# A change to a kernel

A Trainium2 kernel in raw Bass. Each change is traced through the code before it is run; then its result is given, and at the end why.

## The inputs

From the reference program:

~~~python
D_MODEL = 1024
BATCH = 1
SEQ = 256
DEPTH = 1
D_MIX = D_MODEL
MOBA_HEADS = 8
MOBA_HEAD_DIM = 64
MOBA_WIDTH = MOBA_HEADS * MOBA_HEAD_DIM
MOBA_BLOCK = 256
MOBA_TOPK = 3
MOBA_QCHUNK = 128
ROPE_THETA = 500000.0
ROPE_DIM = MOBA_HEAD_DIM // 4
DN_HEADS = 4
DN_KEY_DIM = 128
DN_VAL_DIM = 128
DN_QK_WIDTH = DN_HEADS * DN_KEY_DIM
DN_WIDTH = DN_HEADS * DN_VAL_DIM
DN_CONV = 4
DN_CONV_CH = 2 * DN_QK_WIDTH + DN_WIDTH
DN_CHUNK = 64
IN_SPLITS = (MOBA_WIDTH, MOBA_WIDTH, MOBA_WIDTH, MOBA_WIDTH,
             DN_QK_WIDTH, DN_QK_WIDTH, DN_WIDTH, DN_WIDTH, DN_HEADS, DN_HEADS)
D_IN = sum(IN_SPLITS)
NORM_EPS = 1e-6
NEG_INF = -1e30
kernel_name = "hymba_moba_gated_deltanet_layer"
_drawn_inputs = setup_inputs
def setup_inputs(seed: int = 0) -> dict:
    key = jax.random.key(seed)
    ks = jax.random.split(key, 12)
    f32 = jnp.float32
    nrm = lambda k_, shape: jax.random.normal(k_, shape, f32)
    x = nrm(ks[0], (BATCH, SEQ, D_MODEL))
    c = nrm(ks[1], (BATCH, D_MODEL))
    ada_w = nrm(ks[2], (DEPTH, D_MODEL, 3 * D_MODEL)) * (0.5 * D_MODEL ** -0.5)
    ada_b = 0.01 * nrm(ks[3], (DEPTH, 3 * D_MODEL))
    pre_norm_w = 1.0 + 0.02 * nrm(ks[4], (DEPTH, D_MODEL))
    post_norm_w = 1.0 + 0.02 * nrm(ks[5], (DEPTH, D_MODEL))
    w_in = nrm(ks[6], (DEPTH, D_MODEL, D_IN)) * D_MODEL ** -0.5
    conv_w = nrm(ks[7], (DEPTH, DN_CONV, DN_CONV_CH)) * DN_CONV ** -0.5
    a_log = jnp.log(jax.random.uniform(ks[8], (DEPTH, DN_HEADS), f32, 1.0, 16.0))
    dt = jnp.exp(jax.random.uniform(ks[9], (DEPTH, DN_HEADS), f32, math.log(0.001), math.log(0.1)))
    dt_bias = dt + jnp.log(-jnp.expm1(-dt))
    dn_norm_w = 1.0 + 0.02 * nrm(ks[10], (DEPTH, DN_VAL_DIM))
    w_out = nrm(ks[11], (DEPTH, D_MIX, D_MODEL)) * D_MIX ** -0.5
    return {"x": x, "c": c, "ada_w": ada_w, "ada_b": ada_b, "pre_norm_w": pre_norm_w,
            "post_norm_w": post_norm_w, "w_in": w_in, "conv_w": conv_w, "a_log": a_log,
            "dt_bias": dt_bias, "dn_norm_w": dn_norm_w, "w_out": w_out}
def setup_inputs(seed=0):
    import zlib
    import numpy as np
    out = dict(_drawn_inputs(seed))
    spreads = {}
    factors = {'ada_b': 4.716, 'pre_norm_w': 6.122, 'post_norm_w': 22.603, 'dn_norm_w': 27.97}
    for name, (base, spread) in spreads.items():
        noise = np.random.default_rng([zlib.crc32(name.encode()), seed]).standard_normal(out[name].shape)
        drawn = base * np.exp(spread * noise) if base else spread * noise
        out[name] = __import__('jax').numpy.asarray(drawn.astype(out[name].dtype))
    for name, factor in factors.items():
        out[name] = (out[name] * factor).astype(out[name].dtype)
    return out
~~~

## The kernel

This version passes the check below. Parts that the changes do not touch are left out, as marked.

~~~python
from contextlib import ExitStack
import numpy as np
import concourse.bass as bass
from concourse import mybir
F32 = mybir.dt.float32
F32R = mybir.dt.float32r
ACT = mybir.ActivationFunctionType
ALU = mybir.AluOpType
AX = mybir.AxisListType
P = 128
D = 1024
S = 256
NT = S // P
NK = D // P
# ... lines 15 to 19 left out
NCH = S // CHUNK
EPS = 1e-6
NTH = NT * DH
# ... lines 23 to 29 stand in the diff
C_ID, C_IC, C_COS, C_SIN, C_TRI, C_CHK, C_MA, C_MQ, C_CM, C_LV = 0, 128, 192, 448, 704, 832, 960, 1024, 1088, 1344
NCONST = C_LV + LEVELS * HALF
UNIT = 1024
RAW = 5
SPL = 4
N1 = 2 * NK
N2 = 20
N3 = NK
HQ = 3 * DW // 2
GROUPS = [MQ, MK, MG, MV, MQ + 256, MK + 256, MV + 256, MG + 256, DZ, DZ + 256]
def build(nc, x, c, ada_w, ada_b, pre_w, post_w, w_in, conv_w, a_log, dt_bias, dnw, w_out, const, out):
    with ExitStack() as ctx:
        def sb(name, shape, dt=F32, into=ctx):
            return into.enter_context(nc.sbuf_tensor(name, shape, dt))
        def sem(name):
            return ctx.enter_context(nc.semaphore(name))
        bank = [ctx.enter_context(nc.psum_tensor(f"bank{b}", [P, 512], F32)) for b in range(8)]
        cst = sb("cst", [P, NCONST])
        ident = cst[:, C_ID:C_ID + P]
        pcol = sb("pcol", [P, NROWS])
        convh = sb("convh", [P, 4 * NQKV])
        dnwh = sb("dnwh", [P, 1])
        scale1 = sb("scale1", [P, NK])
        ones = sb("ones", [P, P])
        epsc = sb("epsc", [P, 2])
        sml = sb("sml", [P, 64])
        dab = sb("dab", [P, 8])
        mod_a = sb("mod_a", [P, NK])
        mod_b = sb("mod_b", [P, NK])
# ... lines 59 to 66 left out
        wba = sb("wba", [P, NK, 8])
        wbs = sb("wbs", [P, NK, 16], F32R)
        baT = sb("baT", [16, S])
        hhi = sb("hhi", [P, NK, S], F32R)
        hlo = sb("hlo", [P, NK, S], F32R)
        raw = sb("raw", [P, RAW, UNIT])
        whi = sb("whi", [P, SPL, UNIT], F32R)
# ... lines 74 to 80 stand in the diff
        gm = sb("gm", [P, 4, S])
        gz = sb("gz", [P, 4, S])
        stg = sb("stg", [P, 2, 512])
        with ExitStack() as e:
            ada0 = sb("ada0", [P, NK, 512], into=e)
        with ExitStack() as e:
            xres = sb("xres", [P, NT, D], into=e)
            outb = sb("outb", [P, NT, D], into=e)
# ... lines 89 to 95 stand in the diff
        sb("hold_qkvs", [P, NQKV * S + 1024])
        rot = sb("rot", [P, 3, 512])
        pr, pT = sb("pr", [P, 2, 384]), sb("pT", [P, 2, 384])
        with ExitStack() as e:
            xs = sb("xs", [P, NT, D], into=e)
            xT = xs[:, :, :].rearrange("p t (k s) -> p (t k) s", s=S)
            xn = sb("xn", [P, NT, D], into=e)
            ada1 = sb("ada1", [P, NK, 512], into=e)
            early = sb("early", [P, 2, UNIT], into=e)
            cv = sb("cv", [P, NQKV, S], into=e)
# ... lines 106 to 114 left out
        with ExitStack() as e:
            sq = sb("sq", [P, 4, 512], into=e)
        wT, vnew = th_array("wT"), kw
# ... lines 118 to 137 stand in the diff
        wba_hi, wba_split, baT_ready, baT_copied, ba_ready, ba_abs, ba_ln, g_done, cum_ready, cum_copied, qtok_ready, sq_summed, lsq_done, cols_done, ecol_done = map(
            sem, ("wba_hi", "wba_split", "baT_ready", "baT_copied", "ba_ready", "ba_abs", "ba_ln", "g_done", "cum_ready", "cum_copied", "qtok_ready", "sq_summed", "lsq_done", "cols_done",
                  "ecol_done"))
        rows_ready, rows_exp, row_sums, dec_done, kk_ready, a_done, ktok_ready, ktok_used, vtok_ready, vtok_used, qd_done = map(
            sem, ("rows_ready", "rows_exp", "row_sums", "dec_done", "kk_ready", "a_done", "ktok_ready", "ktok_used",
                  "vtok_ready", "vtok_used", "qd_done"))
        z_ready, z_masked, turned, ti_done, x_ready, t_done, wT_ready, wT_copied = map(
            sem, ("z_ready", "z_masked", "turned", "ti_done", "x_ready", "t_done", "wT_ready", "wT_copied"))
        vnew_ready, vnew_copied, state_ready, state_done, o_ready, osq_done, oss_done, ostd_done, on_done = map(
            sem, ("vnew_ready", "vnew_copied", "state_ready", "state_done", "o_ready", "osq_done", "oss_done", "ostd_done",
                  "on_done"))
        oT_ready, odn_done, odn_hi, odn_split = map(sem, ("oT_ready", "odn_done", "odn_hi", "odn_split"))
        shuffled, times_sin, rope_done, v_copied, gtanh_done, gate_done = map(
            sem, ("shuffled", "times_sin", "rope_done", "v_copied", "gtanh_done", "gate_done"))
        s_ready, nmax_done, p_done, pn_done, pT_ready, pT_copied, pv_ready, oa_done, oa_hi, oa_split = map(
            sem, ("s_ready", "nmax_done", "p_done", "pn_done", "pT_ready", "pT_copied", "pv_ready", "oa_done", "oa_hi",
                  "oa_split"))
        gate_acc, gate_ready, gp_done, y_ready, ysq_done, ysum_done, ygate_done, ystd_done, y_done = map(
            sem, ("gate_acc", "gate_ready", "gp_done", "y_ready", "ysq_done", "ysum_done", "ygate_done", "ystd_done", "y_done"))
# ... lines 157 to 177 left out
        def two(b):
            return bank[b][:, :].rearrange("p (a s) -> p a s", a=2)
# ... lines 180 to 187 left out
        def rows_of(c):
            return slice(c * CHUNK, (c + 1) * CHUNK)
        def ident_of(c):
            return ident[rows_of(c), rows_of(c)]
        def over_cols(ap):
            return ap.unsqueeze(2).to_broadcast([P, DH, P])
        BULK, ATT, YB = [7, 0], [1, 6], [[7, 0], [1, 6]]
        GQK = {0: (qT, 0), 1: (kT, 0), 4: (qT, 2), 5: (kT, 2)}
        GV = {3: 0, 6: 1}
        GG = {2: (gm, 0), 7: (gm, 2), 8: (gz, 0), 9: (gz, 2)}
# ... lines 198 to 204 stand in the diff
        def bank_of_group(u):
            return BULK[u % 2]
        def low_part(n):
            if n in DVE_LO:
                return dve_lo_done, sum(u <= n for u in DVE_LO)
            return lo_done, n + 1 - sum(u <= n for u in DVE_LO)
# ... lines 211 to 217 left out
                return (unit_done, N1 - 2 + j // 2 + 1) if j % 2 == 0 else (group_ready, j // 2 + 1)
            return unit_done, N1 - 2 + N2 // 2 + j - N2 + 1
# ... lines 220 to 238 stand in the diff
                elif n >= N1 + RAW:
                    sp.wait_ge(*low_part(n - RAW))
                if n < N1:
                    k, hf = n // 2, n % 2
                    src, dst = w_in[0, k * P:(k + 1) * P, DQ + hf * HQ:DQ + (hf + 1) * HQ], raw_u(n)
                elif n < N1 + N2:
                    u, hf = (n - N1) // 2, (n - N1) % 2
                    src = w_in[0, hf * 4 * P:(hf + 1) * 4 * P, GROUPS[u]:GROUPS[u] + 256].rearrange("(k p) n -> p k n", p=P)
                    dst = raw_u(n).rearrange("p (k n) -> p k n", k=4)
                else:
                    k = n - N1 - N2
                    src, dst = w_out[0, k * P:(k + 1) * P, :], raw_u(n)
# ... lines 251 to 263 stand in the diff
                sp.dma_start(dab[:, 0:4], dt_bias[0].partition_broadcast(P)).then_inc(dab_loaded, 16)
                sp.dma_start(dab[:, 4:8], a_log[0].partition_broadcast(P)).then_inc(dab_loaded, 16)
                sp.dma_start(wba[:, :, :], w_in[0, :, DBA:DBA + 8].rearrange("(k p) n -> p k n", p=P)).then_inc(wba_loaded, 16)
            def load_gate_bias():
                sp.wait_ge(pool_init, 1)
                sp.dma_start(accg[0:1, :], ada_b[:, 2 * D:3 * D]).then_inc(gbias_loaded, 16)
            def load_last():
# ... lines 271 to 297 stand in the diff
            load_constants()
            load_unit(19)
# ... lines 300 to 327 left out
            for t in range(NT):
                for hf in range(2):
                    sp.wait_ge(y_done, 2 * t + hf + 1)
                    sp.dma_start(out[0, t * P:(t + 1) * P, hf * 512:(hf + 1) * 512],
                                 outb[:, t, hf * 512:(hf + 1) * 512]).then_inc(stored, 16)
            sp.wait_ge(stored, 16 * 2 * NT)
        @block.gpsimd
        def _(pool):
            pool.memset(accg[:, :], 0.0).then_inc(pool_init, 1)
            def lo(n):
# ... lines 338 to 344 stand in the diff
                pool.wait_ge(const_loaded, 16)
                pool.wait_ge(shuffled, r + 1)
                if r >= 1:
                    pool.wait_ge(rope_done, r)
                pool.tensor_tensor(rot[:, 1, :].rearrange("p (a s) -> p a s", a=2), rot[:, 0, :].rearrange("p (a s) -> p a s", a=2),
                                   cst[:, C_SIN:C_SIN + S].unsqueeze(1).to_broadcast([P, 2, S]), ALU.mult).then_inc(times_sin, 1)
            lo(0)
            lo(1)
            lo(3)
            lo(4)
            lo(5)
            lo(6)
            lo(7)
# ... lines 358 to 397 left out
        def _(act):
            steps = [0]
            def link(ins):
                steps[0] += 1
                ins.then_inc(act_step, 1)
                act.wait_ge(act_step, steps[0])
            def hi(n):
                act.wait_ge(*loaded(n))
                if n >= SPL:
                    act.wait_ge(*used_up(n - SPL))
# ... lines 408 to 436 stand in the diff
            def baT_copy():
                act.wait_ge(baT_ready, 1)
                act.activation(baT[:, :], bank[6][0:16, 0:S], ACT.Copy).then_inc(baT_copied, 1)
            def taps(m):
                act.wait_ge(qkv_ready, m + 1)
                for i in (PAIRS[m], PAIRS[m] + 1):
                    act.activation(cv[:, i, :], bank[i // 2][:, (i % 2) * S:(i % 2 + 1) * S], ACT.Copy,
                                   scale=convh[:, 3 * NQKV + i:3 * NQKV + i + 1]).then_inc(tap_done, 1)
            def conv_tanh(m):
# ... lines 446 to 449 left out
                act.activation(th[:, m % 2, :].rearrange("p (a s) -> p a s", a=2), cv[:, i:i + 2, :], ACT.Tanh).then_inc(ctanh_done, 1)
            def squares(j):
                act.wait_ge((ktok_ready, qtok_ready)[j // 2], j % 2 + 1)
                act.activation(sq[:, j, :], bank[(2, 3, 6, 1)[j]][:, :], ACT.Square).then_inc(sq_done, 1)
# ... lines 454 to 487 left out
            def probs(m):
# ... lines 489 to 491 left out
                for e in range(2):
                    for qt in range(NT):
                        i, o, w = 2 * (2 * m + e) + qt, qt * P, (qt + 1) * P
                        act.activation(pr[:, e, o:o + w], bank[ATT[e]][:, o:o + w], ACT.Exp, scale=AD ** -0.5,
                                       bias=stat[:, 16 + i:17 + i], accum_out=stat[:, 32 + i:33 + i]).then_inc(p_done, 1)
# ... lines 497 to 513 left out
            def vnew_copy(n):
                act.wait_ge(vnew_ready, n + 1)
                r = slice((n % 2) * CHUNK, (n % 2 + 1) * CHUNK)
                act.activation(heads(vnew, n // 2)[r], four(2)[r], ACT.Copy).then_inc(vnew_copied, 1)
            def o_norm(t):
                act.wait_ge(o_ready, t + 1)
                act.wait_ge(gate_done, 4)
                act.activation(th[:, t, :], bank[4 + t][:, :], ACT.Square).then_inc(osq_done, 1)
                act.wait_ge(oss_done, t + 1)
                act.activation(stat[:, 56 + 4 * t:60 + 4 * t], stat[:, 48 + 4 * t:52 + 4 * t], ACT.Sqrt, scale=1.0 / DK,
                               bias=epsc[:, 0:1]).then_inc(ostd_done, 1)
            def dn_hi(t):
                act.wait_ge(odn_done, t + 1)
                act.activation(ohi[:, 4:8, t * P:(t + 1) * P], stg[:, t, :].rearrange("p (h s) -> p h s", h=4), ACT.Copy).then_inc(odn_hi, 1)
            def y_norm(t):
                act.wait_ge(oss_done, 2)
                for hf in range(2):
                    act.wait_ge(y_ready, 1 if t == 0 else 2 + hf)
                    if t >= 1 and hf == 0:
                        act.wait_ge(ysq_done, 2 * t)
                    act.activation(th[:, hf, :], bank[YB[t][hf]][:, :], ACT.Square,
# ... lines 535 to 567 stand in the diff
            taps(0)
            hi(17)
# ... lines 570 to 657 left out
        def _(dve):
            steps = [0]
            def link(ins):
# ... lines 661 to 683 stand in the diff
            def lo(n):
                dve.wait_ge(hi_done, n + 1)
                dve.tensor_tensor(split_u(wlo, n), raw_u(n), split_u(whi, n).bitcast(F32), ALU.subtract).then_inc(dve_lo_done, 1)
            def x_rstd():
# ... lines 688 to 701 stand in the diff
                        link(dve.scalar_tensor_tensor(a, w, c_k, a, ALU.mult, ALU.add))
# ... lines 703 to 714 stand in the diff
                    dve.wait_ge(tap_done, 2 * m + 2)
                    for j in range(1, 4):
                        w = convh[:, (3 - j) * NQKV + i:(3 - j) * NQKV + i + 1]
                        ins = dve.scalar_tensor_tensor(cv[:, i, j:], b[:, 0:S - j], w, cv[:, i, j:], ALU.mult, ALU.add)
                        if j < 3 or i == PAIRS[m]:
                            link(ins)
                ins.then_inc(conv_done, 1)
            def conv_silu(m):
                i = PAIRS[m]
                dve.wait_ge(ctanh_done, m + 1)
                dve.scalar_tensor_tensor(qkvs[:, i:i + 2, :], th[:, m % 2, :].rearrange("p (a s) -> p a s", a=2), 1.0, cv[:, i:i + 2, :],
                                         ALU.add, ALU.mult).then_inc(silu_done, 1)
# ... lines 727 to 839 left out
            def gated_heads(m):
# ... lines 841 to 844 left out
                dve.scalar_tensor_tensor(stg[:, m % 2, 0:S], bank[1][:, 0:S], 0.5, gm[:, m, :], ALU.mult, ALU.mult).then_inc(oa_done, 1)
            def heads_lo(m):
                dve.wait_ge(oa_hi, m + 1)
                dve.tensor_tensor(olo[:, m, :], stg[:, m % 2, 0:S], ohi[:, m, :].bitcast(F32), ALU.subtract).then_inc(oa_split, 1)
            def gate_sums(i, k0, k1):
                if i == 0 and k0 == 0:
                    dve.wait_ge(gbias_loaded, 16)
# ... lines 852 to 858 stand in the diff
            def gate_rows(i):
                dve.wait_ge(gate_ready, i + 1)
                dve.wait_ge(postw_loaded, 16)
                dve.tensor_tensor(accg[:, i * 512:(i + 1) * 512], bank[6][:, :], outb[:, 0, i * 512:(i + 1) * 512], ALU.mult).then_inc(gp_done, 1)
# ... lines 863 to 873 left out
            def o_sums(t):
                dve.wait_ge(osq_done, t + 1)
                dve.tensor_reduce(stat[:, 48 + 4 * t:52 + 4 * t], th[:, t, :].rearrange("p (h j) -> p h j", h=4), AX.X, ALU.add).then_inc(oss_done, 1)
# ... lines 877 to 882 left out
            def o_gate(t):
                dve.wait_ge(oT_ready, t + 1)
                dve.wait_ge(oa_split, 4)
                dve.scalar_tensor_tensor(stg[:, t, :].rearrange("p (h s) -> p h s", h=4), four(4 + t), dnwh[:, :], gz[:, :, t * P:(t + 1) * P],
                                         ALU.mult, ALU.mult).then_inc(odn_done, 1)
            def dn_lo(t):
                dve.wait_ge(odn_hi, t + 1)
                dve.tensor_tensor(olo[:, 4:8, t * P:(t + 1) * P], stg[:, t, :].rearrange("p (h s) -> p h s", h=4),
                                  ohi[:, 4:8, t * P:(t + 1) * P].bitcast(F32), ALU.subtract).then_inc(odn_split, 1)
            def finish(t):
                dve.wait_ge(ysq_done, 2 * t + 2)
                dve.tensor_tensor(sml[:, 44 + t:45 + t], sml[:, 40 + 2 * t:41 + 2 * t], sml[:, 41 + 2 * t:42 + 2 * t], ALU.add).then_inc(ysum_done, 1)
                dve.wait_ge(gp_done, 2)
                dve.wait_ge(xres_loaded, 16)
                o = [outb[:, t, hf * 512:(hf + 1) * 512] for hf in range(2)]
                for hf in range(2):
                    dve.tensor_tensor(o[hf], bank[YB[t][hf]][:, :], accg[:, hf * 512:(hf + 1) * 512], ALU.mult).then_inc(ygate_done, 1)
                dve.wait_ge(ystd_done, t + 1)
                link(dve.reciprocal(sml[:, 48 + t:49 + t], sml[:, 46 + t:47 + t]))
                dve.wait_ge(ygate_done, 2 * t + 2)
# ... lines 903 to 928 stand in the diff
            conv(2)
            conv(3)
# ... lines 931 to 1024 left out
        def _(pe):
            def three(out, a, b, ia, ib, start, stop, skip=False):
                pe.matmul(out, a[0][ia], b[0][ib], start=start, stop=False, skip_group_check=skip)
# ... lines 1028 to 1051 stand in the diff
            def qkv_unit_tile(k, i):
                n, o = 2 * k + i // 6, (i % 6) * P
                return three(bank[i // 2][:, (i % 2) * S:(i % 2 + 1) * S], w_parts, h_parts,
                             (slice(None), n % SPL, slice(o, o + P)), (slice(None), k, slice(None)),
# ... lines 1056 to 1070 stand in the diff
                    qkv_unit_tile(k, i)
# ... lines 1072 to 1079 stand in the diff
                ins.then_inc(baT_ready, 1)
            def ba_turn():
                pe.wait_ge(baT_copied, 1)
                for t in range(NT):
                    ins = pe.transpose(bank[6][:, S + 16 * t:S + 16 * t + 16], baT[:, t * P:(t + 1) * P], ident[0:16, 0:16])
                ins.then_inc(ba_ready, 1)
            def half(j):
                u, n = j // 2, N1 + j
# ... lines 1088 to 1094 stand in the diff
                        pe.wait_ge(rope_done, ROPES.index(u - 2) + 1)
                    elif u - 2 in GV:
                        pe.wait_ge(v_copied, VS.index(u - 2) + 1)
# ... lines 1098 to 1100 left out
                for kk in range(4):
                    k = 4 * (j % 2) + kk
                    for i in range(2):
                        out = bank[b][:, i * S:(i + 1) * S]
# ... lines 1105 to 1217 left out
            def u_products(t):
# ... lines 1219 to 1223 left out
                for h in range(DH):
                    i = t * DH + h
                    for c in range(2):
                        r = rows_of(c)
                        ins = pe.matmul(four(2)[r, h, :], tt[r, i, :], vb[r, i, :], start=(h == 0), stop=(t == 0 and h == DH - 1),
                                        skip_group_check=True)
                if t == 0:
                    ins.then_inc(vnew_ready, 1)
            def vnew_products(n):
# ... lines 1233 to 1236 left out
                for h in range(DH):
                    i = t * DH + h
                    ins = pe.matmul(four(2)[r, h, :], wT[:, i, r], state[:, (n - 1) % 2, h, :], start=False, stop=(h == DH - 1),
                                    skip_group_check=True)
# ... lines 1241 to 1251 left out
            def qk_products(t):
                pe.wait_ge(a_done, 4)
                pe.wait_ge(vnew_copied, 2 * t + 2)
                for h in range(DH):
                    i = t * DH + h
                    for c in range(2):
                        r = rows_of(c)
                        ins = pe.matmul(four(4 + t)[r, h, :], qkd[r, i, :], vnew[r, i, :], start=(t == 0 and h == 0), stop=(t == 1 and h == DH - 1),
                                        skip_group_check=True)
# ... lines 1261 to 1320 left out
            def y_products(k, t):
# ... lines 1322 to 1333 left out
                for hf in range(2):
                    ins = three(bank[YB[t][hf]][:, :], o_parts, w_parts, (slice(None), k, slice(t * P, (t + 1) * P)),
                                (slice(None), n % SPL, slice(hf * 512, (hf + 1) * 512)), start=(k == 0), stop=(k == NK - 1))
                if k == NK - 1:
# ... lines 1338 to 1367 stand in the diff
            half(1)
            ba_turn()
# ... lines 1370 to 1520 left out
~~~

## The check

Each version is built for the chip and then run in the instruction-level simulator with its race detector on. The run must end, and the outputs must be finite and agree with the reference within bounds. A version can fail by a data race, a semaphore race, a deadlock, NaN or inf, wrong values, a read of memory that it has not written, or a refusal by the build. The simulator fills memory that was never written with NaN and refuses most reads of bytes that still belong to an earlier tile.

## Change 1, to the kernel above

~~~diff
--- before.py
+++ after.py
@@ -23,7 +23,7 @@
 MQ, MK, MV, MG = 0, AW, 2 * AW, 3 * AW
 DQ, DZ, DBA = 4 * AW, 4 * AW + 3 * DW, 4 * AW + 4 * DW
 NQKV = 3 * DW // P
-R_C, R_SHIFT, R_SCALE, R_PRE, R_DNW, R_CONV = 0, 8, 16, 24, 32, 33
+R_SHIFT, R_SCALE, R_PRE, R_DNW, R_CONV = 0, 8, 16, 24, 25
 NROWS = R_CONV + 4 * NQKV
 LEVELS = 6
 HALF = CHUNK // 2
@@ -74,7 +74,7 @@
         wlo = sb("wlo", [P, SPL, UNIT], F32R)
         accg = sb("accg", [P, D])
         th = sb("th", [P, 2, 512])
-        prow = th[:, 0, 0:P]
+        prow, crow = th[:, 0, 0:P], th[:, 1, 0:P]
         qT = sb("qT", [P, 4, S])
         kT = sb("kT", [P, 4, S])
         vt = sb("vt", [P, NT, AW])
@@ -89,7 +89,7 @@
         sb("hold_ada0", [P, NK * 512])
         with ExitStack() as e:
             qkvs = sb("qkvs", [P, NQKV, S], into=e)
-            acc = sb("acc", [P, 2, 512], into=e)
+            acc = sb("acc", [P, 2, 256], into=e)
         with ExitStack() as e:
             ohi = sb("ohi", [P, NK, S], F32R, into=e)
             olo = sb("olo", [P, NK, S], F32R, into=e)
@@ -118,20 +118,22 @@
         state = sb("state", [P, 2, DH, P])
         on = sb("on", [P, DH, P])
         ada = [ada0, ada1]
-        prow_loaded, ident_loaded, const_loaded, dab_loaded, wba_loaded = map(
-            sem, ("prow_loaded", "ident_loaded", "const_loaded", "dab_loaded", "wba_loaded"))
+        c_loaded, prow_loaded, ident_loaded, const_loaded, dab_loaded, wba_loaded = map(
+            sem, ("c_loaded", "prow_loaded", "ident_loaded", "const_loaded", "dab_loaded", "wba_loaded"))
         gbias_loaded, postw_loaded, xres_loaded, stored = map(sem, ("gbias_loaded", "postw_loaded", "xres_loaded", "stored"))
         x_loaded = [sem(f"x_loaded{t}") for t in range(NT)]
-        ada_loaded = [[sem(f"ada_loaded{s}{h}") for h in range(NK)] for s in range(2)]
+        ada_loaded = [[sem(f"ada_loaded{s}{h}") for h in range(2)] for s in range(4)]
+        gate_loaded = [sem(f"gate_loaded{h}") for h in range(2)]
+        xT_done = [sem(f"xT_done{b}") for b in range(4)]
         raw_loaded = [sem(f"raw_loaded{s}") for s in range(RAW)]
         early_loaded = [sem(f"early_loaded{n}") for n in range(RAW, N1)]
         dve_step, act_step = sem("dve_step"), sem("act_step")
-        pool_init, tt_init, dve_init, prow_turned, pcol_done, c_tanh, sc_done, xms_done, xstd_done, xrstd_done, xn_done, xT_ready, xT_done, expa_done = map(
-            sem, ("pool_init", "tt_init", "dve_init", "prow_turned", "pcol_done", "c_tanh", "sc_done", "xms_done", "xstd_done",
-                  "xrstd_done", "xn_done", "xT_ready",
-                  "xT_done", "expa_done"))
-        acc_done, mod_ready, mod_sum, mod_read, h_done, hhi_done, hlo_done = map(
-            sem, ("acc_done", "mod_ready", "mod_sum", "mod_read", "h_done", "hhi_done", "hlo_done"))
+        ones_set, pool_init, tt_init, dve_init, c_turned, prow_turned, pcol_done, c_tanh, sc_done = map(
+            sem, ("ones_set", "pool_init", "tt_init", "dve_init", "c_turned", "prow_turned", "pcol_done", "c_tanh", "sc_done"))
+        xms0_done, xms1_done, xstd_done, xrstd_done, xn0_done, xn1_done, xT_ready, expa_done = map(
+            sem, ("xms0_done", "xms1_done", "xstd_done", "xrstd_done", "xn0_done", "xn1_done", "xT_ready", "expa_done"))
+        acc_done, mod_ready, direct_done, mod_read, h_done, hhi_done, hlo_done = map(
+            sem, ("acc_done", "mod_ready", "direct_done", "mod_read", "h_done", "hhi_done", "hlo_done"))
         hi_done, lo_done, dve_lo_done, unit_done, group_ready = map(sem, ("hi_done", "lo_done", "dve_lo_done", "unit_done", "group_ready"))
         qkv_ready, tap_done, conv_done, ctanh_done, silu_done, sq_done = map(
             sem, ("qkv_ready", "tap_done", "conv_done", "ctanh_done", "silu_done", "sq_done"))
@@ -198,7 +200,11 @@
         ROPES, VS, GATES = sorted(GQK), sorted(GV), sorted(GG)
         QKV_ORDER = [4, 5, 6, 7, 0, 1, 2, 3, 8, 9, 10, 11]
         PAIRS = QKV_ORDER[::2]
-        DVE_K = (6, 8, 8, 8)
+        DVE_K = (4, 8, 8, 8, 8, 8, 8, 8)
+        def ada_piece(q):
+            return ada[q % 2][:, :, q // 2 % 2 * 256:q // 2 % 2 * 256 + 256]
+        def ada_ready(q, k):
+            return ada_loaded[q % 4][k // 4], 32 * (q // 4 + 1)
         def mod_bank(q):
             return 7 if q == 0 else 6 + q % 2
         DVE_LO = (2, 38, 40)
@@ -220,19 +226,25 @@
         block = ctx.enter_context(nc.Block())
         @block.sync
         def _(sp):
-            for r0, n, src in ((R_C, 8, c.rearrange("a (r p) -> (a r) p", p=P)),
-                               (R_SHIFT, 16, ada_b[:, 0:2 * D].rearrange("a (r p) -> (a r) p", p=P)),
-                               (R_PRE, 8, pre_w.rearrange("a (r p) -> (a r) p", p=P)),
-                               (R_DNW, 1, dnw),
-                               (R_CONV, 4 * NQKV, conv_w.rearrange("a j (i p) -> (a j i) p", p=P))):
-                sp.dma_start(prow[r0:r0 + n, :], src).then_inc(prow_loaded, 16)
-            sp.dma_start(cst[:, 0:C_COS], const[:, 0:C_COS]).then_inc(ident_loaded, 16)
+            def load_c():
+                sp.dma_start(crow[0:8, :], c.rearrange("a (r p) -> (a r) p", p=P)).then_inc(c_loaded, 16)
+                sp.dma_start(cst[:, 0:C_COS], const[:, 0:C_COS]).then_inc(ident_loaded, 16)
+            def load_rows():
+                for r0, n, src in ((R_SHIFT, 16, ada_b[:, 0:2 * D].rearrange("a (r p) -> (a r) p", p=P)),
+                                   (R_PRE, 8, pre_w.rearrange("a (r p) -> (a r) p", p=P)),
+                                   (R_DNW, 1, dnw),
+                                   (R_CONV, 4 * NQKV, conv_w.rearrange("a j (i p) -> (a j i) p", p=P))):
+                    sp.dma_start(prow[r0:r0 + n, :], src).then_inc(prow_loaded, 16)
             def load_ada(q):
-                if q >= 2:
-                    sp.wait_ge(mod_ready, q - 1)
-                for k in range(NK):
-                    src = ada_w[0, k * P:(k + 1) * P, 0:2 * D].rearrange("p (a n) -> p a n", a=2)[:, :, q * 256:(q + 1) * 256]
-                    sp.dma_start(ada[q % 2][:, k, :].rearrange("p (a n) -> p a n", a=2), src).then_inc(ada_loaded[q % 2][k], 16)
+                if q >= 4:
+                    sp.wait_ge(acc_done, q - 3)
+                if q == 4:
+                    sp.wait_ge(direct_done, NK - DVE_K[0])
+                for hf in range(2):
+                    for a in range(2):
+                        src = ada_w[0, 4 * hf * P:(4 * hf + 4) * P, a * D + q * P:a * D + (q + 1) * P]
+                        sp.dma_start(ada_piece(q)[:, 4 * hf:4 * hf + 4, a * P:(a + 1) * P],
+                                     src.rearrange("(k p) n -> p k n", p=P)).then_inc(ada_loaded[q % 4][hf], 16)
             def load_unit(n):
                 if N1 <= n < N1 + RAW:
                     sp.wait_ge(*low_part(n - N1))
@@ -251,13 +263,13 @@
                 sp.dma_start(dst, src).then_inc(loaded(n)[0], 16)
             def load_gate(i):
                 if i == 0:
-                    sp.wait_ge(acc_done, 3)
+                    sp.wait_ge(acc_done, NK)
                 else:
                     sp.wait_ge(gate_acc, NK)
                 for hf in range(2):
                     src = ada_w[0, 4 * hf * P:(4 * hf + 4) * P, 2 * D + i * 512:2 * D + (i + 1) * 512]
                     sp.dma_start(ada0[:, 4 * hf:4 * hf + 4, :],
-                                 src.rearrange("(k p) n -> p k n", p=P)).then_inc(ada_loaded[0][4 * hf], 16)
+                                 src.rearrange("(k p) n -> p k n", p=P)).then_inc(gate_loaded[hf], 16)
             def load_constants():
                 sp.dma_start(cst[:, C_COS:], const[:, C_COS:]).then_inc(const_loaded, 16)
             def load_gates():
@@ -271,27 +283,33 @@
                 sp.wait_ge(gate_acc, 2 * NK)
                 sp.dma_start(outb[:, 0, :], post_w[0].partition_broadcast(P)).then_inc(postw_loaded, 16)
                 sp.dma_start(xres[:, :, :], x[0].rearrange("(t p) n -> p t n", p=P)).then_inc(xres_loaded, 16)
+            load_c()
+            load_rows()
             load_ada(0)
+            load_unit(0)
             load_unit(1)
-            load_unit(0)
+            load_ada(1)
+            load_unit(2)
+            load_unit(3)
+            load_ada(2)
+            load_unit(4)
             load_unit(5)
-            load_ada(1)
-            load_unit(4)
-            load_unit(3)
-            load_unit(2)
+            load_ada(3)
             load_unit(6)
-            load_ada(2)
+            load_unit(7)
+            load_ada(4)
+            load_unit(8)
             load_unit(9)
-            load_unit(8)
-            load_unit(7)
-            load_ada(3)
+            load_ada(5)
+            load_unit(10)
             load_unit(11)
+            load_ada(6)
+            load_unit(12)
+            load_unit(13)
+            load_ada(7)
+            load_unit(14)
+            load_unit(15)
             load_gate_bias()
-            load_unit(10)
-            load_unit(15)
-            load_unit(12)
-            load_unit(14)
-            load_unit(13)
             load_unit(17)
             load_gates()
             load_unit(16)
@@ -338,7 +356,7 @@
                 pool.wait_ge(hi_done, n + 1)
                 pool.tensor_tensor(split_u(wlo, n), raw_u(n), split_u(whi, n).bitcast(F32), ALU.subtract).then_inc(lo_done, 1)
             def start_inverse():
-                pool.wait_ge(hlo_done, 4)
+                pool.wait_ge(hlo_done, NK)
                 pool.wait_ge(ident_loaded, 16)
                 pool.tensor_copy(tt[:, :, :], cst[:, C_IC:C_IC + CHUNK].unsqueeze(1).to_broadcast([P, NTH, CHUNK])).then_inc(tt_init, 1)
             def rope_sin(r):
@@ -408,29 +426,32 @@
                 act.activation(split_u(whi, n), raw_u(n), ACT.Copy).then_inc(hi_done, 1)
             for t in range(NT):
                 act.dma_start(xs[:, t, :], x[0, t * P:(t + 1) * P, :]).then_inc(x_loaded[t], 16)
-            for t in range(NT):
-                act.wait_ge(x_loaded[t], 16)
-                act.activation(xn[:, t, :], xs[:, t, :], ACT.Square, accum_out=sml[:, 16 + t:17 + t]).then_inc(xms_done, 1)
-            act.wait_ge(pcol_done, 1)
-            act.activation(sml[:, 0:8], pcol[:, R_C:R_C + 8], ACT.Tanh, scale=0.5).then_inc(c_tanh, 1)
-            act.wait_ge(xms_done, 2)
-            act.wait_ge(dve_init, 1)
-            act.activation(sml[:, 18:20], sml[:, 16:18], ACT.Sqrt, scale=1.0 / D, bias=epsc[:, 0:1]).then_inc(xstd_done, 1)
-            act.wait_ge(xrstd_done, 1)
-            for t in range(NT):
-                act.activation(xn[:, t, :], xs[:, t, :], ACT.Copy, scale=sml[:, 20 + t:21 + t]).then_inc(xn_done, 1)
+            def c_tanh_():
+                act.wait_ge(c_turned, 1)
+                act.activation(sml[:, 0:8], bank[5][:, 0:8], ACT.Tanh, scale=0.5).then_inc(c_tanh, 1)
+            def x_square():
+                act.wait_ge(dve_init, 1)
+                act.activation(sml[:, 22:23], epsc[:, 0:1], ACT.Sqrt)
+                act.wait_ge(x_loaded[1], 16)
+                act.activation(xn[:, 1, :], xs[:, 1, :], ACT.Square, accum_out=sml[:, 17:18]).then_inc(xms1_done, 1)
+            def x_std():
+                act.wait_ge(xms0_done, 1)
+                act.wait_ge(xms1_done, 1)
+                act.activation(sml[:, 18:20], sml[:, 16:18], ACT.Sqrt, scale=1.0 / D, bias=epsc[:, 0:1]).then_inc(xstd_done, 1)
+            def x_scale():
+                act.wait_ge(xrstd_done, 1)
+                act.activation(xn[:, 0, :], xs[:, 0, :], ACT.Copy, scale=sml[:, 20:21]).then_inc(xn0_done, 1)
             def xT_copy(b):
                 act.wait_ge(xT_ready, b + 1)
-                act.activation(xT[:, 2 * b:2 * b + 2, :], two(b), ACT.Copy).then_inc(xT_done, 1)
+                act.activation(xT[:, 2 * b:2 * b + 2, :], two(b), ACT.Copy).then_inc(xT_done[b], 1)
             def modulated(q):
                 act.wait_ge(mod_read, q + 1)
-                act.wait_ge(xT_done, q + 1)
-                for k in (2 * q, 2 * q + 1):
-                    act.activation(two(6 + q % 2)[:, k % 2, :], xT[:, k, :], ACT.Identity, scale=mod_a[:, k:k + 1],
-                                   bias=mod_b[:, k:k + 1]).then_inc(h_done, 1)
+                act.wait_ge(xT_done[q // 2], 1)
+                act.activation(bank[6 + q % 2][:, 0:S], xT[:, q, :], ACT.Identity, scale=mod_a[:, q:q + 1],
+                               bias=mod_b[:, q:q + 1]).then_inc(h_done, 1)
             def h_hi(q):
-                act.wait_ge(h_done, 2 * q + 2)
-                act.activation(hhi[:, 2 * q:2 * q + 2, :], two(6 + q % 2), ACT.Copy).then_inc(hhi_done, 1)
+                act.wait_ge(h_done, q + 1)
+                act.activation(hhi[:, q, :], bank[6 + q % 2][:, 0:S], ACT.Copy).then_inc(hhi_done, 1)
             def ba_hi():
                 act.wait_ge(wba_loaded, 16)
                 act.activation(wbs[:, :, 0:8], wba[:, :, :], ACT.Copy).then_inc(wba_hi, 1)
@@ -535,33 +556,43 @@
                                    accum_out=sml[:, 40 + 2 * t + hf:41 + 2 * t + hf]).then_inc(ysq_done, 1)
                 act.wait_ge(ysum_done, t + 1)
                 act.activation(sml[:, 46 + t:47 + t], sml[:, 44 + t:45 + t], ACT.Sqrt, scale=1.0 / D, bias=epsc[:, 0:1]).then_inc(ystd_done, 1)
+            c_tanh_()
+            x_square()
+            x_std()
+            x_scale()
+            xT_copy(0)
             hi(0)
-            xT_copy(0)
             modulated(0)
             h_hi(0)
             xT_copy(1)
-            xT_copy(2)
             hi(1)
-            xT_copy(3)
             hi(2)
+            modulated(1)
+            h_hi(1)
             hi(3)
             hi(4)
+            modulated(2)
+            h_hi(2)
             hi(5)
-            modulated(1)
-            h_hi(1)
             hi(6)
+            modulated(3)
+            h_hi(3)
             hi(7)
             hi(8)
-            modulated(2)
-            h_hi(2)
+            modulated(4)
+            h_hi(4)
             hi(9)
             hi(10)
+            modulated(5)
+            h_hi(5)
             hi(11)
             hi(12)
-            modulated(3)
-            h_hi(3)
+            modulated(6)
+            h_hi(6)
             hi(13)
             hi(14)
+            modulated(7)
+            h_hi(7)
             ba_hi()
             hi(15)
             hi(16)
@@ -661,23 +692,35 @@
                 steps[0] += 1
                 ins.then_inc(dve_step, 1)
                 dve.wait_ge(dve_step, steps[0])
-            dve.memset(ones[:, :], 1.0)
+            dve.memset(ones[:, :], 1.0).then_inc(ones_set, 1)
             dve.memset(epsc[:, 0:1], EPS)
             dve.memset(epsc[:, 1:2], DK * EPS).then_inc(dve_init, 1)
-            dve.wait_ge(prow_turned, 1)
-            dve.tensor_copy(pcol[:, :], bank[7][:, 0:NROWS]).then_inc(pcol_done, 1)
-            dve.wait_ge(pcol_done, 1)
-            dve.tensor_scalar(convh[:, :], pcol[:, R_CONV:], 0.5, None, ALU.mult)
-            dve.tensor_scalar(dnwh[:, :], pcol[:, R_DNW:R_DNW + 1], 0.5, None, ALU.mult)
-            dve.tensor_scalar(scale1[:, :], pcol[:, R_SCALE:R_SCALE + 8], 1.0, None, ALU.add)
-            dve.wait_ge(c_tanh, 1)
-            link(dve.scalar_tensor_tensor(sml[:, 8:16], sml[:, 0:8], 1.0, pcol[:, R_C:R_C + 8], ALU.add, ALU.mult))
-            dve.tensor_scalar(sml[:, 24:32], sml[:, 8:16], 0.5, None, ALU.mult).then_inc(sc_done, 1)
-            dve.wait_ge(sc_done, 1)
+            def c_silu():
+                dve.wait_ge(c_tanh, 1)
+                link(dve.scalar_tensor_tensor(sml[:, 8:16], sml[:, 0:8], 1.0, bank[5][:, 0:8], ALU.add, ALU.mult))
+                dve.tensor_scalar(sml[:, 24:32], sml[:, 8:16], 0.5, None, ALU.mult).then_inc(sc_done, 1)
+                dve.wait_ge(sc_done, 1)
+            def x_square():
+                dve.wait_ge(x_loaded[0], 16)
+                dve.tensor_tensor_reduce(xn[:, 0, :], xs[:, 0, :], xs[:, 0, :], 1.0, 0.0, ALU.mult, ALU.add, sml[:, 16:17]).then_inc(xms0_done, 1)
+            def columns_in():
+                dve.wait_ge(prow_turned, 1)
+                dve.tensor_copy(pcol[:, :], bank[4][:, 0:NROWS]).then_inc(pcol_done, 1)
+                dve.wait_ge(pcol_done, 1)
+                link(dve.tensor_scalar(scale1[:, :], pcol[:, R_SCALE:R_SCALE + 8], 1.0, None, ALU.add))
+            def column_halves():
+                dve.wait_ge(pcol_done, 1)
+                dve.tensor_scalar(convh[:, :], pcol[:, R_CONV:], 0.5, None, ALU.mult)
+                dve.tensor_scalar(dnwh[:, :], pcol[:, R_DNW:R_DNW + 1], 0.5, None, ALU.mult)
+            def x_scale():
+                dve.wait_ge(xrstd_done, 1)
+                dve.tensor_scalar(xn[:, 1, :], xs[:, 1, :], sml[:, 21:22], None, ALU.mult).then_inc(xn1_done, 1)
+            def xT_move(b):
+                dve.wait_ge(xT_ready, b + 1)
+                dve.tensor_copy(xT[:, 2 * b:2 * b + 2, :], two(b)).then_inc(xT_done[b], 1)
             def h_lo(q):
                 dve.wait_ge(hhi_done, q + 1)
-                k2 = slice(2 * q, 2 * q + 2)
-                dve.tensor_tensor(hlo[:, k2, :], two(6 + q % 2), hhi[:, k2, :].bitcast(F32), ALU.subtract).then_inc(hlo_done, 1)
+                dve.tensor_tensor(hlo[:, q, :], bank[6 + q % 2][:, 0:S], hhi[:, q, :].bitcast(F32), ALU.subtract).then_inc(hlo_done, 1)
             def ba_lo():
                 dve.wait_ge(wba_hi, 1)
                 dve.tensor_tensor(wbs[:, :, 8:16], wba[:, :, :], wbs[:, :, 0:8].bitcast(F32), ALU.subtract).then_inc(wba_split, 1)
@@ -688,14 +731,15 @@
                 dve.wait_ge(xstd_done, 1)
                 dve.reciprocal(sml[:, 20:22], sml[:, 18:20]).then_inc(xrstd_done, 1)
             def mod_sums(q, k0, k1):
-                a = bank[6 + q % 2][:, :]
+                a = bank[6 + q % 2][:, 0:256]
                 if q == 1 and k0 == 0:
                     dve.wait_ge(mod_read, 1)
                 if q >= 2 and k0 == 0:
                     dve.wait_ge(hlo_done, q - 1)
                 for k in range(k0, k1):
-                    w, c_k = ada[q % 2][:, k, :], sml[:, 24 + k:25 + k]
-                    dve.wait_ge(ada_loaded[q % 2][k], 16 * (q // 2 + 1))
+                    w, c_k = ada_piece(q)[:, k, :], sml[:, 24 + k:25 + k]
+                    if k == k0:
+                        dve.wait_ge(*ada_ready(q, k))
                     if k == 0:
                         link(dve.tensor_scalar(a, w, c_k, None, ALU.mult))
                     elif k < DVE_K[q] - 1:
@@ -703,12 +747,13 @@
                     else:
                         dve.scalar_tensor_tensor(acc[:, q % 2, :], w, c_k, a, ALU.mult, ALU.add).then_inc(acc_done, 1)
             def modulate(q):
-                k2, b = slice(2 * q, 2 * q + 2), bank[mod_bank(q)]
+                b = bank[mod_bank(q)]
                 dve.wait_ge(mod_ready, q + 1)
-                dve.tensor_tensor(b[:, 4:6], b[:, 2:4], scale1[:, k2], ALU.add).then_inc(mod_sum, 1)
-                dve.tensor_tensor(mod_b[:, k2], b[:, 0:2], pcol[:, R_SHIFT + 2 * q:R_SHIFT + 2 * q + 2], ALU.add)
-                dve.wait_ge(mod_sum, q + 1)
-                dve.tensor_tensor(mod_a[:, k2], b[:, 4:6], pcol[:, R_PRE + 2 * q:R_PRE + 2 * q + 2], ALU.mult).then_inc(mod_read, 1)
+                if q == 0:
+                    dve.wait_ge(direct_done, NK - DVE_K[0])
+                dve.tensor_tensor(mod_b[:, q:q + 1], b[:, 0:1], pcol[:, R_SHIFT + q:R_SHIFT + q + 1], ALU.add)
+                dve.scalar_tensor_tensor(mod_a[:, q:q + 1], b[:, 1:2], scale1[:, q:q + 1], pcol[:, R_PRE + q:R_PRE + q + 1],
+                                         ALU.add, ALU.mult).then_inc(mod_read, 1)
             def conv(m):
                 for i in (PAIRS[m], PAIRS[m] + 1):
                     b = bank[i // 2][:, (i % 2) * S:(i % 2 + 1) * S]
@@ -852,7 +897,7 @@
                 a = accg[:, i * 512:(i + 1) * 512]
                 for k in range(k0, k1):
                     if k % 4 == 0:
-                        dve.wait_ge(ada_loaded[0][k], 32 + 16 * (i + 1))
+                        dve.wait_ge(gate_loaded[k // 4], 16 * (i + 1))
                     if k > 0:
                         dve.wait_ge(gate_acc, NK * i + k)
                     dve.scalar_tensor_tensor(a, ada0[:, k, :], sml[:, 24 + k:25 + k], a, ALU.mult, ALU.add).then_inc(gate_acc, 1)
@@ -903,26 +948,45 @@
                 for hf in range(2):
                     dve.scalar_tensor_tensor(o[hf], o[hf], sml[:, 48 + t:49 + t], xres[:, t, hf * 512:(hf + 1) * 512],
                                              ALU.mult, ALU.add).then_inc(y_done, 1)
-            mod_sums(0, 0, 2)
+            c_silu()
+            x_square()
+            mod_sums(0, 0, 4)
             x_rstd()
-            mod_sums(0, 2, 6)
+            x_scale()
+            columns_in()
             modulate(0)
-            mod_sums(1, 0, 2)
+            xT_move(2)
+            xT_move(3)
             h_lo(0)
-            mod_sums(1, 2, 8)
-            lo(2)
-            mod_sums(2, 0, 2)
+            column_halves()
+            mod_sums(1, 0, 4)
+            mod_sums(1, 4, 8)
             modulate(1)
-            mod_sums(2, 2, 4)
             h_lo(1)
+            mod_sums(2, 0, 4)
             mod_sums(2, 4, 8)
-            mod_sums(3, 0, 2)
             modulate(2)
-            mod_sums(3, 2, 4)
             h_lo(2)
+            mod_sums(3, 0, 4)
             mod_sums(3, 4, 8)
             modulate(3)
             h_lo(3)
+            mod_sums(4, 0, 4)
+            mod_sums(4, 4, 8)
+            modulate(4)
+            h_lo(4)
+            mod_sums(5, 0, 4)
+            mod_sums(5, 4, 8)
+            modulate(5)
+            h_lo(5)
+            mod_sums(6, 0, 4)
+            mod_sums(6, 4, 8)
+            modulate(6)
+            h_lo(6)
+            mod_sums(7, 0, 4)
+            mod_sums(7, 4, 8)
+            modulate(7)
+            h_lo(7)
             ba_lo()
             conv(0)
             conv(1)
@@ -1028,24 +1092,34 @@
                 pe.matmul(out, a[1][ia], b[0][ib], start=False, stop=False, skip_group_check=skip)
                 return pe.matmul(out, a[0][ia], b[1][ib], start=False, stop=stop, skip_group_check=skip)
             w_parts, h_parts, o_parts = (whi, wlo), (hhi, hlo), (ohi, olo)
-            pe.wait_ge(prow_loaded, 16 * 5)
-            pe.wait_ge(ident_loaded, 16)
-            pe.transpose(bank[7][:, 0:NROWS], prow[0:NROWS, :], ident[0:NROWS, 0:NROWS]).then_inc(prow_turned, 1)
+            def busy(b, n):
+                pe.wait_ge(ones_set, 1)
+                for _ in range(n):
+                    pe.matmul(bank[b][:, 0:256], ones[:, :], ones[:, 0:1].to_broadcast([P, 256]), start=True, stop=True)
+            def c_turn():
+                pe.wait_ge(c_loaded, 16)
+                pe.wait_ge(ident_loaded, 16)
+                pe.transpose(bank[5][:, 0:8], crow[0:8, :], ident[0:8, 0:8]).then_inc(c_turned, 1)
+            def prow_turn():
+                pe.wait_ge(prow_loaded, 16 * 4)
+                pe.transpose(bank[4][:, 0:NROWS], prow[0:NROWS, :], ident[0:NROWS, 0:NROWS]).then_inc(prow_turned, 1)
             def x_turn(b):
-                pe.wait_ge(xn_done, NT)
+                pe.wait_ge(xn0_done, 1)
+                pe.wait_ge(xn1_done, 1)
                 for k in (2 * b, 2 * b + 1):
                     for t in range(NT):
                         ins = pe.transpose(bank[b][:, (k % 2) * S + t * P:(k % 2) * S + (t + 1) * P], xn[:, t, k * P:(k + 1) * P], ident)
                 ins.then_inc(xT_ready, 1)
             def mod_direct(k):
                 pe.wait_ge(sc_done, 1)
-                pe.wait_ge(ada_loaded[0][k], 16)
-                for i in range(4):
-                    pe.matmul(bank[7][:, i:i + 1], ada[0][:, k, i * P:(i + 1) * P], sml[:, 24 + k:25 + k], start=(k == DVE_K[0] and i == 0),
-                              stop=False, skip_group_check=True)
+                pe.wait_ge(*ada_ready(0, k))
+                for i in range(2):
+                    ins = pe.matmul(bank[7][:, i:i + 1], ada_piece(0)[:, k, i * P:(i + 1) * P], sml[:, 24 + k:25 + k],
+                                    start=(k == DVE_K[0] and i == 0), stop=False, skip_group_check=True)
+                ins.then_inc(direct_done, 1)
             def mod(q):
                 pe.wait_ge(acc_done, q + 1)
-                for i in range(4):
+                for i in range(2):
                     ins = pe.matmul(bank[mod_bank(q)][:, i:i + 1], acc[:, q % 2, i * P:(i + 1) * P], ones[:, 0:1],
                                     start=(q > 0), stop=True, skip_group_check=(q == 0))
                 ins.then_inc(mod_ready, 1)
@@ -1056,15 +1130,19 @@
                              start=(k == 0 and i % 2 == 0), stop=(k == NK - 1), skip=True)
             def qkv_products(n):
                 k = n // 2
-                pe.wait_ge(hlo_done, k // 2 + 1)
+                pe.wait_ge(hlo_done, k + 1)
                 if k == 0:
-                    pe.wait_ge(xT_done, 3 if n == 0 else 4)
+                    for b in range(3 * (n % 2), min(4, 3 * (n % 2) + 3)):
+                        pe.wait_ge(xT_done[b], 1)
+                    if n == 1:
+                        pe.wait_ge(pcol_done, 1)
                 pe.wait_ge(*low_part(n))
                 for i in range(6 * (n % 2), 6 * (n % 2) + 6):
                     ins = qkv_unit_tile(k, i)
                 ins.then_inc(unit_done, 1)
             def last_qkv_products():
                 k = NK - 1
+                pe.wait_ge(hlo_done, NK)
                 pe.wait_ge(*low_part(2 * k))
                 pe.wait_ge(*low_part(2 * k + 1))
                 for m, i in enumerate(PAIRS):
@@ -1072,8 +1150,8 @@
                     qkv_unit_tile(k, i + 1).then_inc(qkv_ready, 1)
             def ba():
                 pe.wait_ge(wba_split, 1)
-                pe.wait_ge(hlo_done, 4)
-                pe.wait_ge(mod_read, 4)
+                pe.wait_ge(hlo_done, NK)
+                pe.wait_ge(mod_read, NK)
                 for k in range(NK):
                     pe.matmul(bank[6][0:16, 0:S], wbs[:, k, :], hhi[:, k, :], start=(k == 0), stop=False, skip_group_check=True)
                     ins = pe.matmul(bank[6][0:8, 0:S], wbs[:, k, 0:8], hlo[:, k, :], start=False, stop=(k == NK - 1), skip_group_check=True)
@@ -1088,7 +1166,7 @@
                 b = bank_of_group(u)
                 if j % 2 == 0:
                     if u == 0:
-                        pe.wait_ge(hlo_done, 4)
+                        pe.wait_ge(hlo_done, NK)
                     elif u == 1:
                         pe.wait_ge(conv_done, 3)
                     elif u - 2 in GQK:
@@ -1338,30 +1416,41 @@
                     ins.then_inc(y_ready, 1)
                 elif t == NT - 1:
                     ins.then_inc(unit_done, 1)
-            mod_direct(6)
-            mod_direct(7)
+            busy(3, 5)
+            c_turn()
+            busy(3, 9)
+            prow_turn()
             x_turn(0)
-            mod(0)
             x_turn(1)
             x_turn(2)
             x_turn(3)
+            mod_direct(4)
+            mod_direct(5)
+            mod_direct(6)
+            mod_direct(7)
+            mod(0)
+            busy(5, 3)
             qkv_products(0)
             qkv_products(1)
             mod(1)
             qkv_products(2)
             qkv_products(3)
+            mod(2)
             qkv_products(4)
             qkv_products(5)
-            mod(2)
+            mod(3)
             qkv_products(6)
             qkv_products(7)
+            mod(4)
             qkv_products(8)
             qkv_products(9)
-            mod(3)
+            mod(5)
             qkv_products(10)
             qkv_products(11)
+            mod(6)
             qkv_products(12)
             qkv_products(13)
+            mod(7)
             last_qkv_products()
             ba()
             half(0)
~~~

### Trace

1. Hunks in order.
- R_ constants: R_C is dropped, so NROWS = 25 + 48 = 73.
- `crow` aliases `th[:, 1, 0:P]`; `acc` shrinks to [P, 2, 256].
- Semaphores: `xT_done` becomes a list; `c_loaded`, `gate_loaded`, `direct_done`, `ones_set` and others are new.
- `DVE_K` gets 8 entries; `ada_piece` and `ada_ready` are added.
- SP: loads are split into eight ada pieces and reordered.
- Pool: `start_inverse` waits for `NK`.
- ACT: the x statistics are split with DVE, and there are eight modulations.
- DVE: new helpers, and a new opening sequence that no longer holds `lo(2)`.
- PE: `busy`, `c_turn`, `prow_turn`, two-column `mod`, new waits and a new order.

2. c path. SP writes `crow[0:8]` and raises `c_loaded` to 16. PE waits for it and for `ident_loaded`, then transposes to bank 5. ACT waits `c_turned` 1 and reads bank 5; DVE reads bank 5 after `c_tanh` 1. The two readers are therefore ordered. `busy(5, 3)` follows `mod(0)`, which waits for `acc_done` 1. DVE raises that after the c_silu reads, closed by `pe.wait_ge(acc_done, q + 1)`.

3. Row path. Four DMAs give `prow_loaded` 64, and `16 * 4` agrees. The rows are 16 + 8 + 1 + 48 = 73, with R_CONV at 25. The result goes to bank 4. `qkv_products(1)` covers tiles 6..11, in banks 3..5, and waits `pcol_done` 1 at k = 0. `qkv_products(0)` covers banks 0..2 only. Closed.

4. x path. DVE squares t = 0 and ACT squares t = 1, each into its own half of xn and its own sml column. `x_std` waits for both. ACT scales t = 0 after `xrstd_done`. Its read of `xs[:, 0]` precedes any xT write, since `x_turn` waits `xn0_done` and `xn1_done`. The xT copies of pairs 0 and 1 are on ACT, 2 and 3 on DVE, each with its own semaphore. `qkv_products(0)` waits b = 0, 1, 2 and `qkv_products(1)` waits b = 3, so banks 0..3 are drained before they are overwritten. The `busy(3, ...)` writes precede `x_turn(3)` on PE, and matmuls complete in program order.

5. Ada pieces. Pieces q = 0..3 occupy (ada0, low), (ada1, low), (ada0, high), (ada1, high). Piece 4 reuses piece 0's place. It waits `acc_done` 1 and `direct_done` 4, which cover the DVE and PE readers. Each half gets two DMAs, 32, and then 64 for q = 4..7. `ada_ready` gives `32 * (q // 4 + 1)`, which agrees. The gate load waits `acc_done` 8, all pieces having been read. Two DMAs can share a half semaphore, but the wait is for their full sum.

6. Sums for q = 0. DVE handles k = 0..3: k = 0 starts in bank 6, k = 3 writes acc slot 0 and raises `acc_done` 1. PE does k = 4..7 into bank 7, columns 0 and 1. Only k = 4, i = 0 starts; column 1 then overwrites on a cleared bit, as the Trainium skill's PSUM page describes. `mod(0)` adds with start=False and raises `mod_ready` 1. `modulate(0)` reads bank 7 and raises `mod_read` 1.

7. Banks after that. `modulated(0)` writes bank 6 after `mod_read` 1, and `h_lo(0)` drains it. `mod_sums(1)` uses bank 7 after `mod_read` 1. `mod_sums(2)` uses bank 6 after `hlo_done` 1. acc slot 0 is rewritten by q = 2 only after DVE passed `mod_ready` 2. No hazard is seen here.

8. The removed `lo(2)`: who now raises the count that unit 2 needs? `DVE_LO = (2, 38, 40)` stays. `low_part(2)` returns `dve_lo_done` and the number of entries <= 2, which is 1. Pool's list is unchanged: `lo(0)`, `lo(1)`, `lo(3)`, and Pool's `lo` raises `lo_done` only. The only printed increment of `dve_lo_done` is in DVE's `lo(n)`. The new DVE opening, from `c_silu()` to `ba_lo()`, `conv(0)`, `conv(1)`, has no `lo` call. No helper called in it has one either.

9. Could a later DVE `lo`, in the part left out, meet the wait? PE runs `qkv_products(0)`, `(1)`, then `mod(1)`, which raises `mod_ready` to 2. Next `qkv_products(2)` has k = 1. Its `hlo_done` 2 wait can be met: DVE runs `modulate(1)`, ACT runs `modulated(1)` and `h_hi(1)` after `hi(2)`, then DVE runs `h_lo(1)`. The next wait is `pe.wait_ge(*low_part(2))`, `dve_lo_done` >= 1, with the value at 0.

10. Meanwhile DVE runs `mod_sums(2, ...)`, raising `acc_done` to 3, and enters `modulate(2)`: `dve.wait_ge(mod_ready, 3)`. That increment is in `mod(2)`, which stands after `qkv_products(3)` on PE. DVE cannot reach `h_lo(2)`, `ba_lo()`, `conv(0)` or anything after. PE waits for DVE and DVE waits for PE. ACT stops at `modulated(2)` on `mod_read` 3, so `hi(5)` and `hi(6)` never run and Pool starves at `lo(5)`. SP stops as well once its waits need later counts. No schedule escapes, since each engine keeps its program order.

11. Would wlo slot 2 hold data regardless? Nothing writes it for unit 2, but the wait stands in front of the read, so stale data is never read.

12. Remaining places. `ba()` waits `hlo_done` 8 and `mod_read` 8, consistent with eight pieces. `tensor_tensor_reduce` takes two SBUF fp32 inputs that both start at partition 0; the Trainium skill does not say more of its arguments. `busy` multiplies ones that are set before `ones_set` is raised. `column_halves` follows `pcol_done`. No earlier fault is shown by these lines.

13. Weighing: the data paths around the new pieces are ordered. The one certain fault is the missing DVE low-part of unit 2. It is met at `qkv_products(2)` on every schedule. The forecast is that PE and DVE wait on each other for ever, with `dve_lo_done` at 0 and `mod_ready` at 2.

Verdict before the run: it deadlocks (chance of passing: 3 in 100).

### Result

The version deadlocked.

~~~text
DeadlockException: Deadlock detected!
simulate(): machine quiescent with 55 timeline(s) still parked — deadlock:
  core 0 I-105: parked on SemWait { wait: SyncWait { sync_type: semaphore, id: 161, ant_name: Some("acc_done"), wait_mode: sem_ge_imm, wait_value: Some(4), wait_reg: None }, receive_overhead_ns: 0 }
  core 0 I-1460: parked on SemWait { wait: SyncWait { sync_type: semaphore, id: 170, ant_name: Some("dve_lo_done"), wait_mode: sem_ge_imm, wait_value: Some(1), wait_reg: None }, receive_overhead_ns: 29 }
~~~

## Trying a fix

Steps 8 to 10 found this: SP's wait for `acc_done` 4 is `load_ada(7)`, and PE's wait for `dve_lo_done` 1 is `low_part(2)`. DVE must again run `lo(2)` before `modulate(2)`; after `h_lo(1)`, `hi(2)` has already passed.

~~~diff
--- before.py
+++ after.py
@@ -964,4 +964,5 @@
             modulate(1)
             h_lo(1)
+            lo(2)
             mod_sums(2, 0, 4)
             mod_sums(2, 4, 8)
~~~

ACT runs `hi(2)` before `h_hi(1)`, so `lo(2)` after `h_lo(1)` finds `hi_done` at 3 and raises `dve_lo_done` to 1. PE then passes units 2 and 3 and reaches `mod(2)`. The later hi, lo, product and mod chain closes for all eight pieces, and slot 2 of wlo has no earlier user. The risk is a fault hidden behind the deadlock, such as a race in left-out code against the reordered loads. That weighs little against the counts that agree. Chance of passing: 88 in 100.

The patched version passed the check.

The run confirms that `lo(2)` after `h_lo(1)` ends the deadlock and that nothing hidden behind it fails the check; the patched version was not run on a chip. What `lo(2)` finds is `hi_done` at 3 or more, since ACT may by then have run `hi(3)` and `hi(4)` too; the wait asks for at least 3, so either is enough. The patch cures the fault, since unit 2's low part is written again. It takes back none of the new schedule except the dropped call, and puts one subtraction back on DVE. Unit 2 could instead go to Pool, by `DVE_LO` and Pool's list together.

## Why change 1 failed

The deciding rule comes from the code: a wait needs an increment that can be reached, from a queue that is not itself blocked behind the waiter. In the kernel before the change, `lo(2)` stood after `mod_sums(1, 2, 8)`, ahead of `modulate(2)`, and protected the wait. A chip would hang too (not run); the Trainium skill's hang-debugging page names unsatisfiable semaphore waits as a usual cause of kernel hangs.

The trace in hindsight. The forecast of a deadlock was right, and for the real cause. Step 8 decided it, and steps 9 and 10 closed the cycle, so later DVE lines that were left out could not help; these steps hold.

The patched version keeps the new ada pieces, the split x statistics and `tensor_tensor_reduce`, so the argument form left open in step 12 is accepted by the build and the simulator. Its pass also agrees with the orderings that steps 2 to 7 found for the new pieces.

To carry over. When a change reorders an engine's call list and drops a call such as `lo(2)`, check every table that assigns that work to the engine, here `DVE_LO` through `low_part`, and find the increment each derived wait now relies on, placed before the engine blocks on the waiter.
